# A change to a kernel

A Trainium2 kernel in raw Bass. Each change is traced through the code before it is run; then its result is given, and at the end why.

## The inputs

From the reference program:

~~~python
D_MODEL = 1024
BATCH = 1
SEQ = 1024
DEPTH = 1
CHUNK = 64
Q_BLOCK = 128
MLA_HEADS = 8
QK_NOPE_DIM = 64
QK_ROPE_DIM = 32
QK_HEAD_DIM = QK_NOPE_DIM + QK_ROPE_DIM
V_HEAD_DIM = 64
Q_LORA_RANK = 256
KV_LORA_RANK = 128
ROPE_THETA = 10000.0
CONV_WIDTH = D_MODEL // 2
CONV_KERNEL = 31
N_BRANCHES = 2
N_GROUPS = 4
EXPERTS_PER_GROUP = 8
N_EXPERTS = N_GROUPS * EXPERTS_PER_GROUP
TOP_K_IN_GROUP = 2
EXPERT_FF = 256
EPS = 1e-6
IN_SIZES = (Q_LORA_RANK, KV_LORA_RANK, QK_ROPE_DIM, 2 * CONV_WIDTH, N_BRANCHES * D_MODEL)
IN_COLS = sum(IN_SIZES)
IN_SPLITS = tuple(int(v) for v in np.cumsum(IN_SIZES)[:-1])
kernel_name = "hybrid_mla_conformer_hiermoe_block"
~~~

The reference program's inputs, by name, type and shape:

~~~text
x: float32 [1, 1024, 1024]
positions: int32 [1, 1024]
g_mix: float32 [1, 1024]
w_in: float32 [1, 1024, 3488]
g_q_lora: float32 [1, 256]
w_uq: float32 [1, 256, 768]
g_kv_lora: float32 [1, 128]
w_ukv: float32 [1, 128, 1024]
g_qk_q: float32 [1, 96]
g_qk_k: float32 [1, 96]
w_o_mla: float32 [1, 512, 1024]
w_dw: float32 [1, 31, 512]
b_dw: float32 [1, 512]
g_conv_ln: float32 [1, 512]
b_conv_ln: float32 [1, 512]
w_conv_out: float32 [1, 512, 1024]
b_gates: float32 [1, 2048]
w_out: float32 [1, 1024, 1024]
g_ffn: float32 [1, 1024]
w_group_router: float32 [1, 1024, 4]
b_group_router: float32 [1, 4]
w_expert_router: float32 [1, 1024, 32]
b_expert_router: float32 [1, 32]
w_e_gate: float32 [1, 32, 1024, 256]
w_e_up: float32 [1, 32, 1024, 256]
w_e_down: float32 [1, 32, 256, 1024]
~~~

## The kernel

This version passes the check below. Parts that the changes do not touch are left out, as marked.

~~~python
import concourse.bass as bass
from concourse import mybir
from contextlib import ExitStack
F32 = mybir.dt.float32
F32R = mybir.dt.float32r
BF16 = mybir.dt.bfloat16
I32 = mybir.dt.int32
U32 = mybir.dt.uint32
ALU = mybir.AluOpType
ACT = mybir.ActivationFunctionType
AX = mybir.AxisListType
P = 128
D = 1024
T = 1024
NTILE = T // P
KD = D // P
HEADS, NOPE, ROPE, VD = 8, 64, 32, 64
QK = NOPE + ROPE
HALF = ROPE // 2
QL, KVL = 256, 128
DOWN = QL + KVL + ROPE
CW = 512
NC = CW // P
TAPS = 31
PAD = TAPS - 1
NG, EPG, FF = 4, 8, 256
NE = NG * EPG
EPS = 1e-6
CHUNK = 64
MASKED = -1e30
THETA = 10000.0
MAXB = 2 * T // P + NE
SLOTS = 4
NBT = MAXB + SLOTS
GLU_UNITS = 2 * NC
GATE_UNITS = 2 * D // P
IN_UNITS = GLU_UNITS + GATE_UNITS
OUT_UNITS = D // P
TAPS_PER_UNIT = 7
LO_SPLIT = 5
LN_UNIT = 20
def build(nc, x, positions, g_mix, w_in, g_q_lora, w_uq, g_kv_lora, w_ukv, g_qk_q, g_qk_k,
# ... lines 43 to 45 left out
    K = 1024
    base = (nc.sbuf_base + 127) // 128 * 128
    at = {"top": base}
    def place(name, shape, dt, offset):
        return nc.alloc_sbuf_tensor_at(name, shape, dt, offset=offset)
    def room(nbytes):
        o = at["top"]
        at["top"] += (nbytes + 31) // 32 * 32
        assert at["top"] <= nc.sbuf_usable_end, at["top"]
        return o
    def small(name, shape, dt=F32):
        n = 2 if dt == BF16 else 4
        for s in shape[1:]:
            n *= s
        return place(name, shape, dt, room(n))
    R1 = room(64 * K)
    R2 = room(64 * K)
    R3 = room(32 * K)
    R6 = room(24 * K)
# ... lines 65 to 76 left out
    UW = T + PAD
    up = [place(f"up{c}", [P, UW], F32, o) for c, o in enumerate((R3 + 16 * K, R3 + 20 * K + 256, R2 + 48 * K, R2 + 56 * K))]
    sg = place("sg", [P, T], F32, R3 + 25 * K)
    QTO = room(8 * K)
# ... lines 81 to 106 left out
    WO = (R2, R2 + 24 * K, R1 + 32 * K, R6)
# ... lines 108 to 116 left out
    QDO = room(NTILE * DOWN * 4)
# ... lines 118 to 123 left out
    before = small("before", [P, P], BF16)
    ones_b = small("ones_b", [P, P], BF16)
    one_row = small("one_row", [1, P])
    vecs = place("vecs", [48, P], F32, R6 + 14 * K)
    V_GM, V_BG, V_BD, V_GL, V_BL, V_GQ, V_GK, V_NQ, V_NK = 0, 8, 24, 28, 32, 36, 38, 39, 40
    NV = 41
# ... lines 130 to 145 left out
    ss3 = small("ss3", [P, 3, NTILE])
    ssh = small("ssh", [P, 2, HEADS])
    nmax = small("nmax", [P, 2])
    rsum = small("rsum", [P, 2, HEADS])
    rinv = small("rinv", [P, HEADS])
    wr = place("wr", [P, KD, NG + NE], F32, R6)
    br = place("br", [1, NG + NE], F32, R6 + 2 * K)
    lg = place("lg", [P, NTILE, NG], F32, R6 + 3 * K)
    le = place("le", [P, NTILE, NE], F32, R6 + 4 * K)
    pen = place("pen", [P, NTILE, NG], F32, R6 + 5 * K)
    tg = place("tg", [P, NTILE, NG], F32, R6 + 5 * K + 512)
    oh = [place(f"oh{i}", [P, NTILE, NE], F32, R3 + 12 * K + i * K) for i in range(2)]
    te = place("te", [P, NTILE, NE], F32, R3 + 14 * K)
    ab = small("ab", [P, NTILE, NE], BF16)
    s8 = [small(f"s8_{i}", [P, NTILE]) for i in range(6)]
    wt = small("wt", [P, 2, NTILE])
    pre = place("pre", [P, NTILE + 1, NE], F32, R3 + 17 * K)
    nb = small("nb", [P, NE])
    incl = small("incl", [P, NE])
    b128 = small("b128", [P, NE])
    rank = place("rank", [P, NTILE, NE], F32, R3 + 15 * K)
    cmp8 = place("cmp8", [P, NE, 8], F32, R3 + 16 * K)
    pos2 = small("pos2", [P, 2, NTILE])
    pidx = small("pidx", [P, 2, NTILE], I32)
    phi_i = small("phi_i", [P, 2, NTILE], I32)
    plo_i = small("plo_i", [P, 2, NTILE], I32)
# ... lines 172 to 179 left out
    down4 = small("down4", [P, NG])
    down32 = small("down32", [P, NE])
    io8 = small("io8", [P, 8])
# ... lines 183 to 197 left out
    h2_d = nc.dram_tensor("h2_rows", (T, D), F32, kind="Internal").ap()
    first_d = nc.dram_tensor("first", (2, P), F32, kind="Internal").ap()
    pb = nc.alloc_psum_tensor("pb", [P, 8, 512], F32)
    def banks(a, n):
        return pb[:, a:a + n, :].rearrange("p b f -> p (b f)")
    ctx = ExitStack()
    with ctx:
        ctx.enter_context(nc.allow_non_contiguous_dma(reason="small per-channel vectors"))
        def sem(name):
            return ctx.enter_context(nc.semaphore(name))
# ... lines 208 to 235 left out
        x1_ps, x1_ok, ss7, rs7, h2_ok, h2t_ps, h2t_ok, lg_ps, lg_ok = [sem(n) for n in
            ("x1_ps", "x1_ok", "ss7", "rs7", "h2_ok", "h2T_ps", "h2T_ok", "logits_ps", "logits_ok")]
        r_in, r_exp, a_ok, rc_ps, route_ok = [sem(n) for n in ("r_in", "r_exp", "assign", "rank_ps", "route_ok")]
# ... lines 239 to 254 left out
        VALUE_COL, GATE_COL, LOGIT_COL = DOWN, DOWN + CW, DOWN + 2 * CW
        PREP = ["qdT", "q0", "q1", "kv0", "kv1", "qT0", "kT0", "qT1", "kT1"]
        GU_BANK = (2, 6)
        WOUT_ORDER = (4, 5, 6, 0, 1, 2, 7, 3)
        EARLY = ((NTILE - 1) * HEADS + 4, (NTILE - 1) * HEADS + 5)
        def slots(j, h, part):
            got = [("oT", j - 1)] if (h, part) == (2, 1) and j else []
            nxt = {(0, 0): "qdT", (0, 1): "q0", (1, 0): "q1", (1, 1): "kv0", (2, 0): "kv1",
                   (5, 0): "qT0", (5, 1): "kT0", (6, 1): "qT1", (7, 1): "kT1"}
            return got + ([(nxt[h, part], j + 1)] if j + 1 < NTILE and (h, part) in nxt else [])
# ... lines 265 to 270 left out
        SMALL_VECS = ((V_GM, g_mix, 8), (V_BG, b_gates, 16), (V_BD, b_dw, 4), (V_GL, g_conv_ln, 4),
# ... lines 272 to 292 left out
            def load_unit(b, col):
                sp.dma_start(ws_raw[:, b, :, :], win_v[:, :, bass.ds(col, P)]).then_inc(ws_in[b], 16)
# ... lines 295 to 340 left out
            def load_expert(b, e, used):
                if used is not None:
                    sp.wait_ge(gu_ps, used)
                sp.dma_start(wgu[b][:, :, 0:FF], w_e_gate[0][bass.ds(e, 1), :, :].rearrange("e (k p) f -> p (e k) f", p=P)).then_inc(w_in0[b], 16)
                sp.dma_start(wgu[b][:, :, FF:2 * FF], w_e_up[0][bass.ds(e, 1), :, :].rearrange("e (k p) f -> p (e k) f", p=P)).then_inc(w_in0[b], 16)
                if used is not None:
                    sp.wait_ge(y_ps, used)
                sp.dma_start(wed[b][:, :, :], w_e_down[0][bass.ds(e, 1), :, :].rearrange("e (k p) f -> p (e k) f", p=P)).then_inc(w_in1[b], 16)
# ... lines 349 to 364 left out
        def _(pool):
            g = nc.gpsimd
            n = [0]
            def link(ins):
                n[0] += 1
                ins.then_inc(pch, 1)
                pool.wait_ge(pch, n[0])
            link(g.memset(ident[:, :], 0.0))
            g.affine_select(out=ident[:, :], in_=ident[:, :], compare_op=ALU.not_equal, fill=1.0, base=0,
                            pattern=[[-1, P]], channel_multiplier=1).then_inc(ident_ok, 1)
            g.memset(mean_w[:, :], 1.0 / CW)
            g.memset(eps[:, :], EPS)
            g.memset(mhalf[:, :, :], -0.5)
            for f in range(HALF):
                g.memset(invf[:, f:f + 1], float(THETA ** (-f / HALF)))
            g.memset(ones_b[:, :], 1.0)
            g.memset(one32[:, :], 1.0)
            g.memset(one_row[:, :], 1.0)
            link(g.memset(before[:, :], 0.0))
            g.affine_select(out=before[:, :], in_=before[:, :], compare_op=ALU.is_ge, fill=1.0, base=0,
                            pattern=[[-1, P]], channel_multiplier=1)
            link(g.memset(mrow[:, :, :], 0.0))
            g.memset(mrow[:, 0, 0:CHUNK], 1.0)
            g.memset(mrow[:, 1, CHUNK:P], MASKED)
            g.iota(trow[:, :], pattern=[[P, NTILE]], base=-T, channel_multiplier=1, allow_small_or_imprecise_dtypes=True)
            g.iota(down4[:, :], pattern=[[-1, NG]], base=NG, channel_multiplier=0, allow_small_or_imprecise_dtypes=True)
            g.iota(down32[:, :], pattern=[[-1, NE]], base=NE, channel_multiplier=0, allow_small_or_imprecise_dtypes=True)
            g.iota(io8[:, :], pattern=[[P, 8]], base=0, channel_multiplier=0, allow_small_or_imprecise_dtypes=True)
            g.iota(io4[:, :], pattern=[[SLOTS, MAXB // SLOTS]], base=0, channel_multiplier=0, allow_small_or_imprecise_dtypes=True).then_inc(consts, 1)
            def rstd(dst, src, count, power):
                link(g.tensor_scalar(dst, src, 1.0 / count, EPS, ALU.mult, ALU.add))
                return g.tensor_tensor(dst, dst, power, ALU.pow)
            for j in range(NTILE):
                pool.wait_ge(s_ss, j + 1)
                rstd(rs1[:, j:j + 1], ss1[:, j:j + 1], D, mhalf[:, 0, 0:1]).then_inc(s_rs, 1)
                if j == 2:
                    pool.wait_ge(dn_hi, 1)
                    g.tensor_tensor(wdn[1][:, LO_SPLIT:KD, :], wdn_raw[:, LO_SPLIT:KD, :], wdn[0][:, LO_SPLIT:KD, :].bitcast(F32), ALU.subtract).then_inc(dn_lo, 1)
            pool.wait_ge(ss3_ok, NTILE)
            for c, width in enumerate((QL, KVL)):
                rstd(ss3[:, c, :], ss3[:, c, :], width, mhalf[:, 0, :]).then_inc(down_rs, 1)
            for t in range(NTILE):
                pool.wait_ge(head_ss, 2 * t + 1)
                link(rstd(ssh[:, 0, :], ssh[:, 0, :], QK, mhalf[:, 0, :]))
                link(g.tensor_tensor(qn[:, :, :], qn[:, :, :], ssh[:, 0, :].unsqueeze(2).broadcast_to([P, HEADS, QK]), ALU.mult))
                rot = qn[:, :, NOPE:QK]
                if t == 0:
                    pool.wait_ge(tab_ok, 1)
                g.tensor_tensor(tmpr[:, :, 0:HALF], rot[:, :, HALF:ROPE], rtab[:, 1, t:t + 1, 0:HALF].broadcast_to([P, HEADS, HALF]), ALU.mult)
                link(g.tensor_tensor(tmpr[:, :, HALF:ROPE], rot[:, :, 0:HALF], rtab[:, 1, t:t + 1, HALF:ROPE].broadcast_to([P, HEADS, HALF]), ALU.mult))
                link(g.tensor_tensor(rot, rot, rtab[:, 0, t:t + 1, :].broadcast_to([P, HEADS, ROPE]), ALU.mult))
                g.tensor_tensor(rot, rot, tmpr[:, :, :], ALU.add).then_inc(qk_ok, 1)
                pool.wait_ge(head_ss, 2 * t + 2)
                link(rstd(ssh[:, 1, :], ssh[:, 1, :], QK, mhalf[:, 0, :]))
                g.tensor_tensor(kn[:, :, 0:NOPE], kn[:, :, 0:NOPE], ssh[:, 1, :].unsqueeze(2).broadcast_to([P, HEADS, NOPE]), ALU.mult)
                g.tensor_tensor(kn[:, :, NOPE:QK], krr[:, t:t + 1, :].broadcast_to([P, HEADS, ROPE]),
                                ssh[:, 1, :].unsqueeze(2).broadcast_to([P, HEADS, ROPE]), ALU.mult).then_inc(qk_ok, 1)
            for j in range(NTILE):
                pool.wait_ge(ss7, j + 1)
                rstd(rs1[:, j:j + 1], ss1[:, j:j + 1], D, mhalf[:, 0, 0:1]).then_inc(rs7, 1)
            g.iota(iop[:, :], pattern=[[1, P]], base=0, channel_multiplier=0, allow_small_or_imprecise_dtypes=True)
            g.iota(iob[:, :], pattern=[[1, NBT]], base=0, channel_multiplier=0, allow_small_or_imprecise_dtypes=True).then_inc(iota_ok, 1)
            pool.wait_ge(a_ok, 1)
            for b in range(2):
                g.memset(hg[b][:, :], 0.0).then_inc(hg_zero, 1)
            for b in range(2):
                pool.dma_start(first_d[b:b + 1, :].rearrange("a p -> p a"), ident[:, 0:1]).then_inc(y_out[b], 16)
            for i in range(2):
                pool.wait_ge(h2_out[i], 16 * NTILE // 2)
            pool.wait_ge(route_ok, 1)
            ntrip = pool.value_load(ntrip_i[0:1, 0:1], min_val=2, max_val=MAXB // SLOTS)
            def gather(b, count):
                pool.wait_ge(ic_ok, count)
                pool.sem_inc(pch, 1)
                g.indirect_dma_start(out=hg[b][:, :], out_offset=None, in_=h2_d,
                                     in_offset=bass.IndirectOffsetOnAxis(ap=icol[b][:, 0:1].bitcast(U32), axis=0),
                                     bounds_check=T - 1, oob_is_err=False).then_inc(hg_in[b], 16)
            def scatter(b, count, before):
                pool.wait_ge(y_a, count + 1)
                pool.sem_inc(pch, 1)
                pool.wait_ge(y_d_ok, count + 1)
                pool.sem_inc(pch, 1)
                pool.wait_ge(y_out[1 - b], before)
                pool.sem_inc(pch, 1)
                g.indirect_dma_start(out=out[0], out_offset=bass.IndirectOffsetOnAxis(ap=rcol[b][:, 0:1].bitcast(U32), axis=0),
                                     in_=yb[b][:, :], in_offset=None, compute_op=ALU.add,
                                     bounds_check=T - 1, oob_is_err=False).then_inc(y_out[b], 16)
            pool.wait_ge(hg_zero, 2)
            for k in range(SLOTS):
                gather(k % 2, k + 1)
            pool.wait_ge(x1_out, 16 * NTILE)
            with pool.Fori(0, ntrip) as i:
                for q in range(SLOTS):
                    gather(q % 2, i * SLOTS + (q + SLOTS + 1))
                    scatter(q % 2, i * SLOTS + (q + 1), i * (8 * SLOTS) + 16 * ((q + 1) // 2 + 1))
            for b in range(2):
                pool.wait_ge(hg_in[b], ntrip * (8 * SLOTS) + 8 * SLOTS)
                pool.wait_ge(y_out[b], ntrip * (8 * SLOTS) + 16)
                pool.sem_inc(y_all, 1)
        @block.scalar
        def _(act):
            a = nc.scalar
            for row, src, n in SMALL_VECS[:4]:
                act.dma_start(vecs[row:row + n, :], src[0].rearrange("(a p) -> a p", p=P)).then_inc(small_in, 16)
            def sumsq(j):
                act.wait_ge(x_in[j], 16)
                if j:
                    act.wait_ge(s_ss, j)
                a.activation(sqj[:, :], xs[:, j, :], ACT.Square, accum_out=ss1[:, j:j + 1]).then_inc(s_ss, 1)
            def down_out(j):
                act.wait_ge(dn_ps, j + 1)
                a.activation(qd[:, j, :], pb[:, 6 + j % 2, 0:DOWN], ACT.Copy).then_inc(dn_ev, 1)
                act.wait_ge(dn_ev, j + 1)
                if j:
                    act.wait_ge(ss3_ok, j)
                for s, (lo, hi) in enumerate(((0, QL), (QL, QL + KVL), (QL + KVL, DOWN))):
                    i = a.activation(sq3[:, lo:hi], qd[:, j, lo:hi], ACT.Square, accum_out=ss3[:, s, j:j + 1])
                i.then_inc(ss3_ok, 1)
# ... lines 483 to 495 left out
            def unit_hi(u):
                act.wait_ge(ws_in[u % 2], 16 * (u // 2 + 1) if u < IN_UNITS else 16 * (IN_UNITS // 2) + 32 * ((u - IN_UNITS) // 2 + 1))
                if u >= 2:
                    act.wait_ge(u_mm, u - 1)
                a.activation(ws[0][:, u % 2, :, :], ws_raw[:, u % 2, :, :], ACT.Copy).then_inc(u_hi, 1)
            def misc(kind, t):
                s = at_stage[kind, t]
                M = pb[:, 7, :]
# ... lines 504 to 566 left out
            def exps(n):
                j, h = divmod(n, HEADS)
                w = (j + 1) * P
                act.wait_ge(mx_ok, n + 1)
                if n >= 2:
                    act.wait_ge(pt_ok, n - 1)
                a.activation(pr[:, n % 2, 0:w], banks(2 * (n % 2), 2)[:, 0:w], ACT.Exp,
                             bias=nmax[:, n % 2:n % 2 + 1], accum_out=rsum[:, j % 2, h:h + 1]).then_inc(ex_ok, 1)
# ... lines 575 to 600 left out
            def wout_half(k):
                if k in (0, 2):
                    act.wait_ge(u_mm, IN_UNITS + OUT_UNITS - 1 + k // 2)
                a.activation(wout_hi[k][:, :], wout[:, k, :], ACT.Copy).then_inc(wo_hi_ok, 1)
# ... lines 605 to 618 left out
            def half_two(j):
                act.wait_ge(h2t_ps, j + 1)
                if j >= 2:
                    act.wait_ge(lg_ps, j - 1)
                a.activation(h2T[:, j % 2, :, :], banks(4, 2).rearrange("p (k t) -> p k t", k=KD), ACT.Copy).then_inc(h2t_ok, 1)
            for j in range(NTILE):
                act.wait_ge(x1_ok, j + 1)
                if j:
                    act.wait_ge(ss7, j)
                a.activation(sq7[:, :], x1[:, j, :], ACT.Square, accum_out=ss1[:, j:j + 1]).then_inc(ss7, 1)
                if j >= 1:
                    half_two(j - 1)
            half_two(NTILE - 1)
            for k in range(2):
                act.wait_ge(r_in, k + 1)
                if k == 0:
                    a.activation(tg[:, :, :], tg[:, :, :], ACT.Exp).then_inc(r_exp, 1)
                else:
                    a.activation(s8[3][:, :], s8[3][:, :], ACT.Exp).then_inc(r_exp, 1)
            act.wait_ge(route_ok, 1)
            ntrip = act.value_load(ntrip_i[0:1, 0:1], min_val=2, max_val=MAXB // SLOTS)
            with act.Fori(0, ntrip) as i:
                for q in range(SLOTS):
                    nth = i * SLOTS + (q + 1)
                    act.wait_ge(gu_ps, nth)
                    a.activation(sil[:, :], pb[:, GU_BANK[q % 2], 0:FF], ACT.Silu).then_inc(sil_ok, 1)
                    act.wait_ge(y_ps, nth)
                    act.wait_ge(wc_ok, nth)
                    a.activation(yb[q % 2][:, 0:512], pb[:, 4, :], ACT.Copy, scale=wcol[q % 2][:, :]).then_inc(y_a, 1)
        @block.vector
        def _(dve):
            v = nc.vector
            n = [0]
            def link(ins):
                n[0] += 1
                ins.then_inc(dch, 1)
                dve.wait_ge(dch, n[0])
            def diagonal(j):
                dve.wait_ge(s_rs, j + 1)
                v.tensor_scalar(diag[:, j % 2, :], ident[:, :], rs1[:, j:j + 1], None, ALU.mult).then_inc(s_xn, 1)
            dve.wait_ge(ident_ok, 1)
            diagonal(0)
# ... lines 661 to 671 left out
            def lo_half(j):
                dve.wait_ge(s_hi, j + 1)
                v.tensor_tensor(hT[1][:, :, j * P:(j + 1) * P], hp[:, j % 2, :, :],
                                hT[0][:, :, j * P:(j + 1) * P].bitcast(F32), ALU.subtract).then_inc(s_lo, 1)
            for j in range(NTILE):
                dve.wait_ge(s_xt, j + 1)
# ... lines 678 to 680 left out
                v.tensor_tensor(hp[:, j % 2, :, :], banks(2 * (j % 2), 2).rearrange("p (k t) -> p k t", k=KD),
                                vcol[:, V_GM:V_GM + KD].unsqueeze(2).broadcast_to([P, KD, P]), ALU.mult).then_inc(s_hp, 1)
                if j + 2 < NTILE:
                    diagonal(j + 2)
                lo_half(j)
                if j == 0:
                    dve.wait_ge(dn_hi, 1)
                    v.tensor_tensor(wdn[1][:, 0:LO_SPLIT, :], wdn_raw[:, 0:LO_SPLIT, :], wdn[0][:, 0:LO_SPLIT, :].bitcast(F32), ALU.subtract).then_inc(dn_lo, 1)
            def unit_lo(u):
                dve.wait_ge(u_hi, u + 1)
                if u >= 2:
                    dve.wait_ge(u_mm, u - 1)
                v.tensor_tensor(ws[1][:, u % 2, :, :], ws_raw[:, u % 2, :, :], ws[0][:, u % 2, :, :].bitcast(F32), ALU.subtract).then_inc(u_lo, 1)
            def tap(k):
                c, t = divmod(k, TAPS)
                w = dwc[:, t * NC + c:t * NC + c + 1]
                src = up[c][:, t:t + T]
                if t == 0:
                    link(v.tensor_scalar(cv[:, c, :], src, w, vcol[:, V_BD + c:V_BD + c + 1], ALU.mult, ALU.add))
                else:
                    i = v.scalar_tensor_tensor(out=cv[:, c, :], in0=src, scalar=w, in1=cv[:, c, :], op0=ALU.mult, op1=ALU.add)
                    if t < TAPS - 1:
                        link(i)
                    else:
                        i.then_inc(conv_done, 1)
            def rotary_angles():
# ... lines 707 to 710 left out
                TWO_PI = 6.283185307179586
# ... lines 712 to 719 left out
                PI = 3.1415925
# ... lines 721 to 728 left out
                def gain(w, half):
                    return gqk[:, w, NOPE + half * HALF:NOPE + (half + 1) * HALF].unsqueeze(1).broadcast_to([P, NTILE, HALF])
# ... lines 731 to 741 left out
            def misc(kind, t):
                s = at_stage[kind, t]
                M = pb[:, 7, :]
# ... lines 745 to 800 left out
            def rowmax(n):
                j, h = divmod(n, HEADS)
                dve.wait_ge(sc_ok, n + 1)
                if n >= 2:
                    dve.wait_ge(ex_ok, n - 1)
                v.tensor_reduce(out=nmax[:, n % 2:n % 2 + 1], in_=banks(2 * (n % 2), 2)[:, 0:(j + 1) * P],
                                axis=AX.X, op=ALU.max, negate=True).then_inc(mx_ok, 1)
            def conv_lo(c):
                dve.wait_ge(sp_hi, c + 1)
                v.tensor_tensor(aT[1][:, 4 + 2 * c:6 + 2 * c, :], cv[:, 2 * c:2 * c + 2, :], aT[0][:, 4 + 2 * c:6 + 2 * c, :].bitcast(F32), ALU.subtract).then_inc(sp_lo, 1)
# ... lines 811 to 814 left out
            for m in range(NTILE * HEADS):
# ... lines 816 to 830 left out
                if h + 1 == HEADS:
# ... lines 832 to 836 left out
                    v.tensor_tensor(On[:, :].rearrange("p (h c) -> p h c", h=HEADS), pb[:, 6, :].rearrange("p (h c) -> p h c", h=HEADS),
                                    rinv[:, :].unsqueeze(2).broadcast_to([P, HEADS, VD]), ALU.mult).then_inc(on_ok, 1)
            conv_lo(1)
            for c in range(2):
                dve.wait_ge(sp_hi, c + 3)
                v.tensor_tensor(aT[1][:, 2 * c:2 * c + 2, :], attnT[:, 2 * c:2 * c + 2, :], aT[0][:, 2 * c:2 * c + 2, :].bitcast(F32), ALU.subtract).then_inc(sp_lo, 1)
            def wout_rest(k, count):
                dve.wait_ge(wo_hi_ok, count)
                v.tensor_tensor(wout_lo[:, k, :], wout[:, k, :], wout_hi[k][:, :].bitcast(F32), ALU.subtract).then_inc(wo_lo_ok, 1)
            def merged_lo(c):
                dve.wait_ge(mg_hi_ok, c + 1)
                v.tensor_tensor(mg[1][:, c, :], gates[:, c, :], mg[0][:, c, :].bitcast(F32), ALU.subtract).then_inc(mg_lo_ok, 1)
            for c in range(OUT_UNITS):
                dve.wait_ge(u_mm, IN_UNITS + c + 1)
                v.tensor_tensor(gates[:, c, :], gates[:, c, :], banks(4 * (c % 2), 2), ALU.mult)
                v.tensor_tensor(gates[:, KD + c, :], gates[:, KD + c, :], banks(4 * (c % 2) + 2, 2), ALU.mult).then_inc(yab_used, 1)
                dve.wait_ge(yab_used, c + 1)
                v.tensor_tensor(gates[:, c, :], gates[:, c, :], gates[:, KD + c, :], ALU.add).then_inc(mg_ok, 1)
                if c + 2 < OUT_UNITS:
                    unit_lo(IN_UNITS + c + 2)
# ... lines 857 to 859 left out
                if c == 6:
                    wout_rest(0, 5)
                    wout_rest(1, 6)
            wout_rest(2, 7)
            wout_rest(3, 8)
            def logits_out(j):
                dve.wait_ge(lg_ps, j + 1)
                v.tensor_copy(lg[:, j, :], pb[:, 6, 0:NG])
                v.tensor_copy(le[:, j, :], pb[:, 6, NG:NG + NE]).then_inc(lg_ok, 1)
            dve.wait_ge(gff_in, 16 * 5)
            for j in range(NTILE):
                dve.wait_ge(x1_ps, j + 1)
                dve.wait_ge(xb_in[j % 2], 16 * (j // 2 + 1))
                v.tensor_tensor(x1[:, j, :], xb[:, j % 2, :], banks(2 * (j % 2), 2), ALU.add).then_inc(x1_ok, 1)
                dve.wait_ge(ss7, j + 1)
                dve.wait_ge(rs7, j + 1)
                if j >= 2:
                    dve.wait_ge(h2_out[j % 2], 16 * (j // 2))
                    dve.wait_ge(h2t_ps, j - 1)
                v.scalar_tensor_tensor(out=h2[:, j % 2, :], in0=x1[:, j, :], scalar=rs1[:, j:j + 1], in1=gffb[:, :], op0=ALU.mult, op1=ALU.mult).then_inc(h2_ok, 1)
                if j >= 2:
                    logits_out(j - 2)
            logits_out(NTILE - 2)
            logits_out(NTILE - 1)
            dve.wait_ge(lg_ok, NTILE)
            def bc(t, n):
                return t.unsqueeze(2).broadcast_to([P, NTILE, n])
            def row(t, n):
                return t.unsqueeze(1).broadcast_to([P, NTILE, n])
            link(v.reduce_max(s8[0][:, :], lg[:, :, :], axis=AX.X))
            link(v.tensor_tensor(tg[:, :, :], lg[:, :, :], bc(s8[0][:, :], NG), ALU.subtract))
            link(v.scalar_tensor_tensor(out=pen[:, :, :], in0=tg[:, :, :], scalar=0.0, in1=row(down4[:, :], NG), op0=ALU.is_ge, op1=ALU.mult))
            v.reduce_max(s8[1][:, :], pen[:, :, :], axis=AX.X).then_inc(r_in, 1)
            dve.wait_ge(r_in, 1)
            link(v.tensor_tensor(pen[:, :, :], pen[:, :, :], bc(s8[1][:, :], NG), ALU.is_equal))
            link(v.tensor_scalar(pen[:, :, :], pen[:, :, :], -1.0, -MASKED, ALU.add, ALU.mult))
            grp = le[:, :, :].rearrange("p j (g e) -> p (j g) e", g=NG)
            link(v.tensor_tensor(grp, grp, pen[:, :, :].rearrange("p j g -> p (j g)").unsqueeze(2).broadcast_to([P, NTILE * NG, EPG]), ALU.add))
            for c in range(2):
                m = s8[1 + c]
                link(v.reduce_max(m[:, :], le[:, :, :], axis=AX.X))
                link(v.tensor_tensor(te[:, :, :], le[:, :, :], bc(m[:, :], NE), ALU.is_ge))
                link(v.tensor_tensor(te[:, :, :], te[:, :, :], row(down32[:, :], NE), ALU.mult))
                link(v.reduce_max(s8[0][:, :], te[:, :, :], axis=AX.X))
                link(v.tensor_tensor(oh[c][:, :, :], te[:, :, :], bc(s8[0][:, :], NE), ALU.is_equal))
                if c == 0:
                    link(v.scalar_tensor_tensor(out=le[:, :, :], in0=oh[0][:, :, :], scalar=2 * MASKED, in1=le[:, :, :], op0=ALU.mult, op1=ALU.add))
            v.tensor_tensor(ab[:, :, :], oh[0][:, :, :], oh[1][:, :, :], ALU.add).then_inc(a_ok, 1)
            v.tensor_tensor(s8[3][:, :], s8[2][:, :], s8[1][:, :], ALU.subtract).then_inc(r_in, 1)
            dve.wait_ge(rc_ps, 1)
            v.memset(pre[:, 0, :], 0.0)
            link(v.tensor_copy(pre[:, 1:NTILE + 1, :], pb[:, 0, NE * NTILE:2 * NE * NTILE].rearrange("p (j e) -> p j e", j=NTILE)))
            for j in range(1, NTILE):
                link(v.tensor_tensor(pre[:, j + 1, :], pre[:, j + 1, :], pre[:, j, :], ALU.add))
            link(v.tensor_tensor(cmp8[:, :, :], pre[:, NTILE, :].unsqueeze(2).broadcast_to([P, NE, 8]), io8[:, :].unsqueeze(1).broadcast_to([P, NE, 8]), ALU.is_gt))
            link(v.reduce_sum(nb[:, :], cmp8[:, :, :], axis=AX.X))
            link(v.tensor_tensor_scan(incl[:, :], one32[:, :], nb[:, :], 0.0, ALU.mult, ALU.add))
            dve.wait_ge(iota_ok, 1)
            def block_experts(lo, hi):
                n = hi - lo
                link(v.tensor_tensor(cmpb[:, lo:hi, :], incl[0:1, :].unsqueeze(1).broadcast_to([1, n, NE]), iob[0:1, lo:hi].unsqueeze(2).broadcast_to([1, n, NE]), ALU.is_le))
                link(v.reduce_sum(bexp_f[:, lo:hi], cmpb[:, lo:hi, :], axis=AX.X))
                return v.tensor_scalar(bexp[:, lo:hi], bexp_f[:, lo:hi], float(NE - 1), None, ALU.min)
            v.tensor_scalar(cmp4[:, :], io4[:, :], incl[0:1, NE - 1:NE], None, ALU.is_lt)
            block_experts(0, SLOTS)
            link(v.reduce_sum(ntrip_f[:, :], cmp4[:, :], axis=AX.X))
            v.tensor_copy(ntrip_i[:, 0:1], ntrip_f[:, :])
            v.tensor_scalar(ntrip_i[:, 1:2], ntrip_f[:, :], 1.0, None, ALU.subtract).then_inc(route_ok, 1)
            v.tensor_tensor(rank[:, :, :], pb[:, 0, 0:NE * NTILE].rearrange("p (j e) -> p j e", j=NTILE), pre[:, 0:NTILE, :], ALU.add)
            link(v.tensor_tensor(b128[:, :], incl[:, :], nb[:, :], ALU.subtract))
            link(v.scalar_tensor_tensor(out=rank[:, :, :], in0=row(b128[:, :], NE), scalar=float(P), in1=rank[:, :, :], op0=ALU.mult, op1=ALU.add))
            for c in range(2):
                link(v.tensor_tensor(oh[c][:, :, :], oh[c][:, :, :], rank[:, :, :], ALU.mult))
            for c in range(2):
                i = v.reduce_sum(pos2[:, c, :], oh[c][:, :, :], axis=AX.X)
            link(i)
            link(v.tensor_copy(pidx[:, :, :], pos2[:, :, :]))
            v.tensor_single_scalar(phi_i[:, :, :], pidx[:, :, :], 7, op=ALU.logical_shift_right)
            link(v.tensor_single_scalar(plo_i[:, :, :], pidx[:, :, :], P - 1, op=ALU.bitwise_and))
            v.tensor_copy(phi[:, :, :], phi_i[:, :, :])
            link(v.tensor_copy(plo[:, :, :], plo_i[:, :, :]))
            def flat(t):
                return t.rearrange("p c j -> p (c j)").unsqueeze(2)
            def count(t, n):
                return t.unsqueeze(1).broadcast_to([P, 2 * NTILE, n])
# ... lines 945 to 948 left out
            i.then_inc(ohpb_ok, 1)
            dve.wait_ge(r_exp, 1)
            link(v.reduce_sum(s8[4][:, :], tg[:, :, :], axis=AX.X))
            dve.wait_ge(r_exp, 2)
            link(v.tensor_scalar(s8[5][:, :], s8[3][:, :], 1.0, None, ALU.add))
            link(v.tensor_tensor(s8[4][:, :], s8[4][:, :], s8[5][:, :], ALU.mult))
# ... lines 955 to 957 left out
            for b in range(2):
                v.tensor_scalar(icol[b][:, :], stok[:, b:b + 1], 0.0, None, ALU.add).then_inc(ic_ok, 1)
            link(v.tensor_tensor(wt[:, 1, :], wt[:, 0, :], s8[3][:, :], ALU.mult))
            v.tensor_tensor(ohb[:, :, :], ohb[:, :, :], flat(wt[:, :, :]).broadcast_to([P, 2 * NTILE, NBT]), ALU.mult).then_inc(wt_ok, 1)
            block_experts(SLOTS, NBT).then_inc(bexp_ok, 1)
            dve.wait_ge(swt_ps, 1)
            v.tensor_copy(swt[:, :], pb[:, 7, 0:NBT]).then_inc(stok_ok, 1)
            ntrip = dve.value_load(ntrip_i[0:1, 0:1], min_val=2, max_val=MAXB // SLOTS)
            def gathered_T(b, count, col):
                dve.wait_ge(hgt_ps, count)
                v.tensor_copy(hgT[b][:, :, :], banks(0, 2).rearrange("p (k t) -> p k t", k=KD)).then_inc(hgt_ok, 1)
                v.tensor_scalar(icol[b][:, :], stok[:, bass.ds(col, 1)], 0.0, None, ALU.add).then_inc(ic_ok, 1)
            for k in range(2):
                gathered_T(k, k + 1, k + 2)
# ... lines 972 to 986 left out
        def _(pe):
            t_ = nc.tensor
            def three(out, w, m, start, stop):
                t_.matmul(out, w(0), m(0), start=start, stop=False)
                t_.matmul(out, w(0), m(1), start=False, stop=False)
                return t_.matmul(out, w(1), m(0), start=False, stop=stop)
            def scaled_T(j):
                pe.wait_ge(s_xn, j + 1)
                pe.wait_ge(x_in[j], 16)
                if j >= 2:
                    pe.wait_ge(s_hp, j - 1)
                for k in range(KD):
                    i = t_.matmul(banks(2 * (j % 2), 2)[:, k * P:(k + 1) * P], xs[:, j, k * P:(k + 1) * P], diag[:, j % 2, :], start=True, stop=True)
                i.then_inc(s_xt, 1)
# ... lines 1001 to 1020 left out
            def misc(kind, t):
                s = at_stage[kind, t]
                M = pb[:, 7, :]
# ... lines 1024 to 1048 left out
            def unit(b, between=None):
                for f in range(2):
                    for k in range(KD):
                        if between and (f, k) in between:
                            misc(between[f, k], 0)
                        i = three(pb[:, 2 * b + 2 + f, :], lambda s: ws[s][:, b, k, :], lambda s: hT[s][:, k, f * 512:(f + 1) * 512], k == 0, k == KD - 1)
                i.then_inc(u_mm, 1)
# ... lines 1056 to 1083 left out
            def scores(n):
                j, h = divmod(n, HEADS)
                w = (j + 1) * P
                if h % 4 == 0:
                    pe.wait_ge(m_free, at_stage[f"kT{h // 4}", j] + 1)
                if n >= 2:
                    pe.wait_ge(ex_ok, n - 1)
                S = banks(2 * (n % 2), 2)
                for f in range(0, w, 512):
                    e = min(w, f + 512)
                    t_.matmul(S[:, f:e], qT[0:QK, j % 2, h * P:(h + 1) * P], kT[0:QK, h, f:e], start=True, stop=(e < w))
                t_.matmul(S[:, w - P:w], mrow[0:1, 0, :], mrow[0:1, 1, :], start=False, stop=True).then_inc(sc_ok, 1)
            def probs_T(n):
                j, h = divmod(n, HEADS)
                pe.wait_ge(ex_ok, n + 1)
                if n >= 1:
                    pe.wait_ge(pt_d, n)
                    if (n - 1) // HEADS >= 4:
                        pe.wait_ge(pt_a, n - 4 * HEADS)
                for k in range(j + 1):
                    i = t_.transpose(banks(4, 2)[:, k * P:(k + 1) * P], pr[:, n % 2, k * P:(k + 1) * P], ident[:, :])
                i.then_inc(pt_ok, 1)
            def pv(n):
                j, h = divmod(n, HEADS)
                pe.wait_ge(pt_d, n + 1)
                if j >= 4:
                    pe.wait_ge(pt_a, n + 1 - 4 * HEADS)
                if h == 0 and j:
                    pe.wait_ge(on_ok, j)
                for k in range(j + 1):
                    i = t_.matmul(pb[:, 6, h * VD:(h + 1) * VD], pT[:, n % 2, k * P:(k + 1) * P], vv[:, k, h * VD:(h + 1) * VD], start=(k == 0), stop=(k == j))
                i.then_inc(pv_ok, 1)
# ... lines 1116 to 1133 left out
            def branches(b, first=False):
                for br_ in (1, 0):
                    for f in range(2):
                        for k in range(4):
                            if first and f == 0 and k % 2 == 0:
                                pe.wait_ge(sp_lo, 1 + k // 2 + 2 * (1 - br_))
                            i = three(pb[:, 4 * b + 2 * br_ + f, :], lambda s: ws[s][:, b, 4 * br_ + k, :],
                                      lambda s: aT[s][:, 4 * br_ + k, f * 512:(f + 1) * 512], k == 0, k == 3)
                i.then_inc(u_mm, 1)
# ... lines 1143 to 1153 left out
            def h2_T(j):
                pe.wait_ge(h2_ok, j + 1)
                if j >= 1:
                    pe.wait_ge(h2t_ok, j)
                for k in range(KD):
                    i = t_.transpose(banks(4, 2)[:, k * P:(k + 1) * P], h2[:, j % 2, k * P:(k + 1) * P], ident[:, :])
                i.then_inc(h2t_ps, 1)
            def logits(j):
                pe.wait_ge(h2t_ok, j + 1)
                if j >= 1:
                    pe.wait_ge(lg_ok, j)
                for k in range(KD):
                    t_.matmul(pb[:, 6, 0:NG + NE], h2T[:, j % 2, k, :], wr[:, k, :], start=(k == 0), stop=False)
                t_.matmul(pb[:, 6, 0:NG + NE], one_row[0:1, :], br[0:1, :], start=False, stop=True).then_inc(lg_ps, 1)
            for j in range(NTILE):
                if j >= 2:
# ... lines 1170 to 1178 left out
                    pe.wait_ge(gff_in, 16 * 5)
                i.then_inc(x1_ps, 1)
                if j >= 1:
                    h2_T(j - 1)
                if j >= 2:
                    logits(j - 2)
            logits(NTILE - 2)
            h2_T(NTILE - 1)
            logits(NTILE - 1)
            pe.wait_ge(a_ok, 1)
            A = ab[:, :, :].rearrange("p j e -> p (j e)")
            t_.matmul(pb[:, 0, 0:NE * NTILE], before[:, :], A, start=True, stop=True)
            t_.matmul(pb[:, 0, NE * NTILE:2 * NE * NTILE], ones_b[:, :], A, start=True, stop=True).then_inc(rc_ps, 1)
            pe.wait_ge(ohpb_ok, 1)
            for m in range(2 * NTILE):
                i = t_.matmul(pb[:, 6, 0:NBT], ohp[:, m, :], ohbt[:, m, :], start=(m == 0), stop=(m == 2 * NTILE - 1))
            i.then_inc(slot_ps, 1)
            pe.wait_ge(wt_ok, 1)
            for m in range(2 * NTILE):
                i = t_.matmul(pb[:, 7, 0:NBT], ohp[:, m, :].bitcast(F32), ohb[:, m, :], start=(m == 0), stop=(m == 2 * NTILE - 1))
            i.then_inc(swt_ps, 1)
            pe.wait_ge(route_ok, 1)
# ... lines 1201 to 1203 left out
            def gather_T(b, gathers):
                pe.wait_ge(hg_in[b], gathers)
                for k in range(KD):
                    i = t_.transpose(banks(0, 2)[:, k * P:(k + 1) * P], hg[b][:, k * P:(k + 1) * P], ident[:, :])
                i.then_inc(hgt_ps, 1)
            def gate_up(q, i, hgts):
                pe.wait_ge(w_in0[q], i * 32 + 32)
                pe.wait_ge(hgt_ok, hgts)
                for k in range(KD):
                    m = t_.matmul(pb[:, GU_BANK[q % 2], :], hgT[q % 2][:, k, :], wgu[q][:, k, :], start=(k == 0), stop=(k == KD - 1))
                m.then_inc(gu_ps, 1)
# ... lines 1215 to 1242 left out
_INS = ["x", "positions", "g_mix", "w_in", "g_q_lora", "w_uq", "g_kv_lora", "w_ukv", "g_qk_q", "g_qk_k",
# ... lines 1244 to 1246 left out
_OUTS = [((1, T, D), "float32")]
def kernel(**inputs):
# ... lines 1249 to 1253 left out
    for name in _INS:
        a = np.ascontiguousarray(inputs[name])
        arrays[f"in_{name}"] = a
        args.append(nc.dram_tensor(f"in_{name}", a.shape, mybir.dt.from_np(a.dtype), kind="ExternalInput").ap())
    for i, (shape, dtype) in enumerate(_OUTS):
        args.append(nc.dram_tensor(f"out_{i}", shape, mybir.dt.from_np(np.dtype(dtype)), kind="ExternalOutput").ap())
# ... lines 1260 to 1263 left out
~~~

## The check

Each version is built for the chip and then run in the instruction-level simulator with its race detector on. The run must end, and the outputs must be finite and agree with the reference within bounds. A version can fail by a data race, a semaphore race, a deadlock, NaN or inf, wrong values, a read of memory that it has not written, or a refusal by the build. The simulator fills memory that was never written with NaN and refuses most reads of bytes that still belong to an earlier tile.

## Change 1, to the kernel above

~~~diff
--- before.py
+++ after.py
@@ -152,14 +152,13 @@
     br = place("br", [1, NG + NE], F32, R6 + 2 * K)
     lg = place("lg", [P, NTILE, NG], F32, R6 + 3 * K)
     le = place("le", [P, NTILE, NE], F32, R6 + 4 * K)
-    pen = place("pen", [P, NTILE, NG], F32, R6 + 5 * K)
-    tg = place("tg", [P, NTILE, NG], F32, R6 + 5 * K + 512)
-    oh = [place(f"oh{i}", [P, NTILE, NE], F32, R3 + 12 * K + i * K) for i in range(2)]
-    te = place("te", [P, NTILE, NE], F32, R3 + 14 * K)
-    ab = small("ab", [P, NTILE, NE], BF16)
+    pen = place("pen", [P, NG], F32, R6 + 3 * K + 128)
+    tg = place("tg", [P, NTILE, NG], F32, R6 + 3 * K + 256)
+    te = place("te", [P, NE], F32, R6 + 3 * K + 384)
+    ab = small("ab", [P, NTILE + 1, NE], BF16)
+    oh = [place(f"oh{i}", [P, NTILE, NE], F32, R6 + o * K) for i, o in enumerate((5, 7))]
     s8 = [small(f"s8_{i}", [P, NTILE]) for i in range(6)]
     wt = small("wt", [P, 2, NTILE])
-    pre = place("pre", [P, NTILE + 1, NE], F32, R3 + 17 * K)
     nb = small("nb", [P, NE])
     incl = small("incl", [P, NE])
     b128 = small("b128", [P, NE])
@@ -379,6 +378,7 @@
                 g.memset(invf[:, f:f + 1], float(THETA ** (-f / HALF)))
             g.memset(ones_b[:, :], 1.0)
             g.memset(one32[:, :], 1.0)
+            g.memset(ab[:, NTILE, :], 0.0)
             g.memset(one_row[:, :], 1.0)
             link(g.memset(before[:, :], 0.0))
             g.affine_select(out=before[:, :], in_=before[:, :], compare_op=ALU.is_ge, fill=1.0, base=0,
@@ -424,7 +424,7 @@
                 rstd(rs1[:, j:j + 1], ss1[:, j:j + 1], D, mhalf[:, 0, 0:1]).then_inc(rs7, 1)
             g.iota(iop[:, :], pattern=[[1, P]], base=0, channel_multiplier=0, allow_small_or_imprecise_dtypes=True)
             g.iota(iob[:, :], pattern=[[1, NBT]], base=0, channel_multiplier=0, allow_small_or_imprecise_dtypes=True).then_inc(iota_ok, 1)
-            pool.wait_ge(a_ok, 1)
+            pool.wait_ge(a_ok, NTILE)
             for b in range(2):
                 g.memset(hg[b][:, :], 0.0).then_inc(hg_zero, 1)
             for b in range(2):
@@ -866,6 +866,25 @@
                 dve.wait_ge(lg_ps, j + 1)
                 v.tensor_copy(lg[:, j, :], pb[:, 6, 0:NG])
                 v.tensor_copy(le[:, j, :], pb[:, 6, NG:NG + NE]).then_inc(lg_ok, 1)
+            def route(j):
+                dve.wait_ge(lg_ok, j + 1)
+                col, L = slice(j, j + 1), le[:, j, :]
+                link(v.reduce_max(s8[0][:, col], lg[:, j, :], axis=AX.X))
+                link(v.tensor_scalar(tg[:, j, :], lg[:, j, :], s8[0][:, col], None, ALU.subtract))
+                link(v.scalar_tensor_tensor(out=pen[:, :], in0=tg[:, j, :], scalar=0.0, in1=down4[:, :], op0=ALU.is_ge, op1=ALU.mult))
+                link(v.reduce_max(s8[1][:, col], pen[:, :], axis=AX.X))
+                link(v.tensor_scalar(pen[:, :], pen[:, :], s8[1][:, col], -1.0, ALU.is_equal, ALU.add))
+                grp = L.rearrange("p (g e) -> p g e", g=NG)
+                link(v.scalar_tensor_tensor(out=grp, in0=pen[:, :].unsqueeze(2).broadcast_to([P, NG, EPG]), scalar=-MASKED, in1=grp, op0=ALU.mult, op1=ALU.add))
+                for c in range(2):
+                    top = s8[1 + c][:, col]
+                    link(v.reduce_max(top, L, axis=AX.X))
+                    link(v.scalar_tensor_tensor(out=te[:, :], in0=L, scalar=top, in1=down32[:, :], op0=ALU.is_ge, op1=ALU.mult))
+                    link(v.reduce_max(s8[0][:, col], te[:, :], axis=AX.X))
+                    link(v.tensor_scalar(oh[c][:, j, :], te[:, :], s8[0][:, col], None, ALU.is_equal))
+                    if c == 0:
+                        link(v.scalar_tensor_tensor(out=L, in0=oh[0][:, j, :], scalar=2 * MASKED, in1=L, op0=ALU.mult, op1=ALU.add))
+                v.tensor_tensor(ab[:, j, :], oh[0][:, j, :], oh[1][:, j, :], ALU.add).then_inc(a_ok, 1)
             dve.wait_ge(gff_in, 16 * 5)
             for j in range(NTILE):
                 dve.wait_ge(x1_ps, j + 1)
@@ -879,39 +898,17 @@
                 v.scalar_tensor_tensor(out=h2[:, j % 2, :], in0=x1[:, j, :], scalar=rs1[:, j:j + 1], in1=gffb[:, :], op0=ALU.mult, op1=ALU.mult).then_inc(h2_ok, 1)
                 if j >= 2:
                     logits_out(j - 2)
-            logits_out(NTILE - 2)
-            logits_out(NTILE - 1)
-            dve.wait_ge(lg_ok, NTILE)
-            def bc(t, n):
-                return t.unsqueeze(2).broadcast_to([P, NTILE, n])
+                    route(j - 2)
+            for j in (NTILE - 2, NTILE - 1):
+                logits_out(j)
+                route(j)
+            dve.wait_ge(a_ok, NTILE)
+            v.tensor_tensor(s8[3][:, :], s8[2][:, :], s8[1][:, :], ALU.subtract).then_inc(r_in, 1)
             def row(t, n):
                 return t.unsqueeze(1).broadcast_to([P, NTILE, n])
-            link(v.reduce_max(s8[0][:, :], lg[:, :, :], axis=AX.X))
-            link(v.tensor_tensor(tg[:, :, :], lg[:, :, :], bc(s8[0][:, :], NG), ALU.subtract))
-            link(v.scalar_tensor_tensor(out=pen[:, :, :], in0=tg[:, :, :], scalar=0.0, in1=row(down4[:, :], NG), op0=ALU.is_ge, op1=ALU.mult))
-            v.reduce_max(s8[1][:, :], pen[:, :, :], axis=AX.X).then_inc(r_in, 1)
-            dve.wait_ge(r_in, 1)
-            link(v.tensor_tensor(pen[:, :, :], pen[:, :, :], bc(s8[1][:, :], NG), ALU.is_equal))
-            link(v.tensor_scalar(pen[:, :, :], pen[:, :, :], -1.0, -MASKED, ALU.add, ALU.mult))
-            grp = le[:, :, :].rearrange("p j (g e) -> p (j g) e", g=NG)
-            link(v.tensor_tensor(grp, grp, pen[:, :, :].rearrange("p j g -> p (j g)").unsqueeze(2).broadcast_to([P, NTILE * NG, EPG]), ALU.add))
-            for c in range(2):
-                m = s8[1 + c]
-                link(v.reduce_max(m[:, :], le[:, :, :], axis=AX.X))
-                link(v.tensor_tensor(te[:, :, :], le[:, :, :], bc(m[:, :], NE), ALU.is_ge))
-                link(v.tensor_tensor(te[:, :, :], te[:, :, :], row(down32[:, :], NE), ALU.mult))
-                link(v.reduce_max(s8[0][:, :], te[:, :, :], axis=AX.X))
-                link(v.tensor_tensor(oh[c][:, :, :], te[:, :, :], bc(s8[0][:, :], NE), ALU.is_equal))
-                if c == 0:
-                    link(v.scalar_tensor_tensor(out=le[:, :, :], in0=oh[0][:, :, :], scalar=2 * MASKED, in1=le[:, :, :], op0=ALU.mult, op1=ALU.add))
-            v.tensor_tensor(ab[:, :, :], oh[0][:, :, :], oh[1][:, :, :], ALU.add).then_inc(a_ok, 1)
-            v.tensor_tensor(s8[3][:, :], s8[2][:, :], s8[1][:, :], ALU.subtract).then_inc(r_in, 1)
             dve.wait_ge(rc_ps, 1)
-            v.memset(pre[:, 0, :], 0.0)
-            link(v.tensor_copy(pre[:, 1:NTILE + 1, :], pb[:, 0, NE * NTILE:2 * NE * NTILE].rearrange("p (j e) -> p j e", j=NTILE)))
-            for j in range(1, NTILE):
-                link(v.tensor_tensor(pre[:, j + 1, :], pre[:, j + 1, :], pre[:, j, :], ALU.add))
-            link(v.tensor_tensor(cmp8[:, :, :], pre[:, NTILE, :].unsqueeze(2).broadcast_to([P, NE, 8]), io8[:, :].unsqueeze(1).broadcast_to([P, NE, 8]), ALU.is_gt))
+            total = pb[:, 0, NE * NTILE:NE * (NTILE + 1)]
+            link(v.tensor_tensor(cmp8[:, :, :], total.unsqueeze(2).broadcast_to([P, NE, 8]), io8[:, :].unsqueeze(1).broadcast_to([P, NE, 8]), ALU.is_gt))
             link(v.reduce_sum(nb[:, :], cmp8[:, :, :], axis=AX.X))
             link(v.tensor_tensor_scan(incl[:, :], one32[:, :], nb[:, :], 0.0, ALU.mult, ALU.add))
             dve.wait_ge(iota_ok, 1)
@@ -925,9 +922,8 @@
             link(v.reduce_sum(ntrip_f[:, :], cmp4[:, :], axis=AX.X))
             v.tensor_copy(ntrip_i[:, 0:1], ntrip_f[:, :])
             v.tensor_scalar(ntrip_i[:, 1:2], ntrip_f[:, :], 1.0, None, ALU.subtract).then_inc(route_ok, 1)
-            v.tensor_tensor(rank[:, :, :], pb[:, 0, 0:NE * NTILE].rearrange("p (j e) -> p j e", j=NTILE), pre[:, 0:NTILE, :], ALU.add)
             link(v.tensor_tensor(b128[:, :], incl[:, :], nb[:, :], ALU.subtract))
-            link(v.scalar_tensor_tensor(out=rank[:, :, :], in0=row(b128[:, :], NE), scalar=float(P), in1=rank[:, :, :], op0=ALU.mult, op1=ALU.add))
+            link(v.scalar_tensor_tensor(out=rank[:, :, :], in0=row(b128[:, :], NE), scalar=float(P), in1=pb[:, 0, 0:NE * NTILE].rearrange("p (j e) -> p j e", j=NTILE), op0=ALU.mult, op1=ALU.add))
             for c in range(2):
                 link(v.tensor_tensor(oh[c][:, :, :], oh[c][:, :, :], rank[:, :, :], ALU.mult))
             for c in range(2):
@@ -1185,10 +1181,13 @@
             logits(NTILE - 2)
             h2_T(NTILE - 1)
             logits(NTILE - 1)
-            pe.wait_ge(a_ok, 1)
-            A = ab[:, :, :].rearrange("p j e -> p (j e)")
-            t_.matmul(pb[:, 0, 0:NE * NTILE], before[:, :], A, start=True, stop=True)
-            t_.matmul(pb[:, 0, NE * NTILE:2 * NE * NTILE], ones_b[:, :], A, start=True, stop=True).then_inc(rc_ps, 1)
+            pe.wait_ge(a_ok, NTILE)
+            N = NE * (NTILE + 1)
+            t_.matmul(pb[:, 0, 0:N], before[:, :], ab[:, :, :].rearrange("p j e -> p (j e)"), start=True, stop=False)
+            for j in range(NTILE):
+                i = t_.matmul(pb[:, 0, NE * (j + 1):N].rearrange("p (j e) -> p j e", e=NE), ones_b[:, :],
+                              ab[:, j:j + 1, :].broadcast_to([P, NTILE - j, NE]), start=False, stop=(j == NTILE - 1))
+            i.then_inc(rc_ps, 1)
             pe.wait_ge(ohpb_ok, 1)
             for m in range(2 * NTILE):
                 i = t_.matmul(pb[:, 6, 0:NBT], ohp[:, m, :], ohbt[:, m, :], start=(m == 0), stop=(m == 2 * NTILE - 1))
~~~

### Trace

1. Hunks in order.
 - Placement: `pen` becomes [P, 4] at R6+3K+128, `tg` moves to R6+3K+256, `te` becomes [P, 32] at R6+3K+384. `oh` moves to R6+5K and R6+7K, `ab` gains a ninth row, and `pre` goes.
 - Pool: memset of `ab[:, NTILE, :]`, and the wait on `a_ok` goes from 1 to NTILE.
 - Vector: a new per-tile `route(j)` increments `a_ok` once per call, and is called inside the x1 loop and twice after it.
 - Vector: the batched routing is removed with its helper `bc`. One subtract into `s8[3]` stays, with `.then_inc(r_in, 1)`. The `pre` work goes, `total` is read from PSUM bank 0, and the rank sum folds into one op.
 - Tensor: waits `a_ok` at NTILE, then issues one `before` matmul and eight `ones_b` matmuls into bank 0, then `rc_ps`.
 - The scalar block has no hunk.

2. Bytes in R6. `wr` takes 8·36·4 = 1152 bytes from R6, and `br` 144 from 2K. `lg` takes 8·4·4 = 128 from 3K, so it ends where `pen` begins. `pen` is 16 bytes and ends at 3K+144. `tg` covers 3K+256 to 3K+384, and `te` 3K+384 to 3K+512. `le` is 1024 bytes, 4K to 5K. `oh[0]` covers 5K to 6K and `oh[1]` 7K to 8K. Nothing in this printed set overlaps. Whether another tensor lives in 5K to 8K while the x1 loop runs depends on lines 65 to 145 and 172 to 197, which are left out. `ab` grows by 64 bytes, a small growth.

3. Is each operand in `route` legal and ordered? With j = 0, `dve.wait_ge(lg_ok, 1)` follows the copy into `le`. The `lg` copy precedes it on the same queue, and the `le` copy's increment is the last of the two. VectorE executes in strict FIFO, so the wait on the `le` copy's increment covers the earlier `lg` copy too. Every op after that is in `link`, which waits for its own `dch` count. The pointer scalars are [P, 1] fp32. `te`, `pen` and `s8[0][:, col]` are reused only after linked readers. The last op, into `ab`, reads `oh` after linked writes. For j = 3 and j = 7 the same lines hold with `lg_ok` at 4 and 8.

4. `a_ok` arithmetic. `route(j - 2)` runs for j = 2..7, giving routes 0 to 5, and the loop after adds 6 and 7. That is eight increments, all from VectorE, and all three waiters want 8. PE's `logits(7)` needs `lg_ok` at 7, given by `logits_out(6)`, which precedes `route(6)`, so no cycle arises there. `h2_T` and `logits` do not wait on `a_ok`.

5. PSUM prefix. N = 32·9 = 288 columns, 1152 bytes, inside bank 0. The first matmul has start=True and covers all 288 columns, so every later one adds. For j = 0 the output is columns 32 to 288 viewed as [P, 8, 32], with `ab[:, 0:1, :]` broadcast to 8. For j = 4 it is columns 160 to 288 with 4 copies, and for j = 7 columns 256 to 288 with 1. Row r thus receives the sum of tiles below r, and row 8 receives all eight tiles plus `before` times zeros. Those zeros come from the Pool memset, issued before a linked memset and long before Pool's later work on which the tiles depend. The values are the old rank-plus-`pre` sums, small integers. That is correct.

6. Readers of bank 0. `cmp8` has `total` in PSUM and `io8` in SBUF, so only one tensor input is from PSUM. The rank op has `b128` in SBUF and bank 0 as in1, again one. PE next writes bank 0 in `gather_T`, after its wait on `ohpb_ok`, which VectorE increments after the rank op. The order holds.

7. Removed blocks and their semaphores. The old block carried `dve.wait_ge(r_in, 1)` and two increments of `r_in`: one on `v.reduce_max(s8[1][:, :], pen[:, :, :], axis=AX.X).then_inc(r_in, 1)`, one on the `s8[3]` subtract. In the new code `route` writes `s8[1]` through `link`, which increments `dch`. The only printed increment of `r_in` left is the one on the subtract. Who waits on `r_in`? The scalar block, unchanged: `for k in range(2): act.wait_ge(r_in, k + 1)`.

8. Following that by hand. For k = 0, `r_in` is 1 after the subtract, so ScalarE runs Exp on `tg` and `r_exp` becomes 1. `tg` is complete, since the subtract sits behind all routes. For k = 1, ScalarE waits for `r_in` at 2. No printed line raises it again, so the Exp on `s8[3]` is never issued.

9. Does VectorE depend on it? It passes `rc_ps`, `iota_ok`, increments `route_ok` and `ohpb_ok`, passes `dve.wait_ge(r_exp, 1)`, and does the reduce into `s8[4]`. Then comes `dve.wait_ge(r_exp, 2)`, which only the second Exp can meet. VectorE stops there. `wt_ok` is never raised, so PE stops at `pe.wait_ge(wt_ok, 1)`. Pool stops in `gather(0, 1)` on `ic_ok`. ScalarE never reaches its wait on `route_ok`. No engine can release another.

10. Could an unseen line supply the missing count? Lines 945 to 948 and 955 to 957 are not printed. The second group stands after the `r_exp` wait at 2, so it could not help. The first ends in the `ohpb_ok` increment and builds one-hot tensors. The old code had exactly the two counts that ScalarE's two waits need, so a third there is implausible.

11. Remaining places, briefly. `bc` is no longer defined, and no printed later line uses it. `row` is still defined before its use with `b128`. `pre` has no printed reader left. The Pool hg memsets come later than before, after all routes, which only delays them.

12. Weighing. The stall on `r_in` happens on every schedule, because one increment faces a wait for 2. An overlap of `oh` at R6+5K to 8K with something live in the x1 loop is possible but not shown by any printed line, and would be met earlier if real. The forecast is a hang: ScalarE waiting on `r_in` at 2 and VectorE on `r_exp` at 2.

Verdict before the run: it deadlocks (chance of passing: 3 in 100).

### Result

The version deadlocked.

~~~text
DeadlockException: Deadlock detected!
simulate(): machine quiescent with 44 timeline(s) still parked — deadlock:
  core 0 I-1794: parked on SemWait { wait: SyncWait { sync_type: semaphore, id: 191, ant_name: Some("r_in"), wait_mode: sem_ge_imm, wait_value: Some(2), wait_reg: None }, receive_overhead_ns: 8 }
  core 0 I-3333: parked on SemWait { wait: SyncWait { sync_type: semaphore, id: 192, ant_name: Some("r_exp"), wait_mode: sem_ge_imm, wait_value: Some(2), wait_reg: None }, receive_overhead_ns: 7 }
  core 0 I-402: parked on SemWait { wait: SyncWait { sync_type: semaphore, id: 209, ant_name: Some("hg_in0"), wait_mode: sem_ge_imm, wait_value: Some(16), wait_reg: None }, receive_overhead_ns: 0 }
  core 0 I-6487: parked on SemWait { wait: SyncWait { sync_type: semaphore, id: 224, ant_name: Some("token_weights"), wait_mode: sem_ge_imm, wait_value: Some(1), wait_reg: None }, receive_overhead_ns: 29 }
[cut]
~~~

## Trying a fix

Steps 7 to 9 found it: I-1794 wants `r_in` at 2 and I-3333 wants `r_exp` at 2; the message is cut. The unconverted line is ScalarE's `act.wait_ge(r_in, k + 1)`. The remaining increment already follows both Exp inputs, so both iterations need count 1.

~~~diff
--- before.py
+++ after.py
@@ -631,5 +631,5 @@
             half_two(NTILE - 1)
             for k in range(2):
-                act.wait_ge(r_in, k + 1)
+                act.wait_ge(r_in, 1)
                 if k == 0:
                     a.activation(tg[:, :, :], tg[:, :, :], ACT.Exp).then_inc(r_exp, 1)
~~~

The single `r_in` increment follows the linked `tg` writes and comes from the `s8[3]` subtract itself, so count 1 covers both inputs. Both Exps still raise `r_exp`, to 2, which releases VectorE and then `wt_ok`. No storage is added. The remaining risk is a fault the stall hid: an unseen tensor live in the new `oh` bytes, or the PSUM prefix sum. The printed placements and column arithmetic hold, so a pass is expected. Chance of passing: 88 in 100.

The patched version passed the check.

The run confirms that one count of `r_in` serves both Exps and that no hidden fault shows in the simulator; the patched version was not run on a chip. The patch cures the fault. It restores no separate early count for the Exp on `tg`. That Exp still waits for the `s8[3]` subtract, as it already did after the change.

## Why change 1 failed

The rule, from code and message: a wait for a count above the sum of all increments never ends. Before the change two increments of `r_in`, one behind the `tg` writes and one on the `s8[3]` subtract, met the two waits of the scalar block.

A chip would hang too: the Trainium skill's page on debugging hangs names unsatisfiable semaphore waits as a cause. That is not run.

The trace in hindsight. The forecast was right. Steps 7 to 9 decided it.

Step 3, "Every op after that is in `link`", is false: 15 of the 16 ops in `route` are linked, and the last, into `ab`, carries `.then_inc(a_ok, 1)`. No harm follows.

Step 11, "come later than before, after all routes", is unsupported: in the old code the hg memsets also followed all the routing.

Step 10 rested partly on left-out lines and a guess; the parked `r_in` wait settles it. Step 2 calls lines 65 to 145 left out, but some of them are printed, among them the `WO` line, which names R6. Its doubt about R6 at 5K to 8K is answered for the simulator only, since the patched version keeps those placements and passes. Step 9's stop of Pool on `ic_ok` is not in the printed part of the message.

To carry over. When batched work is moved into a per-tile helper, list every `then_inc` on the removed lines and recount each semaphore against the waits in all engine blocks, including blocks that the diff does not touch.
